# A change to a kernel

A Trainium2 kernel in raw Bass. Each change is traced through the code before it is run; then its result is given, and at the end why.

## The inputs

From the reference program:

~~~python
D_MODEL = 1024
BATCH = 1
SEQ = 512
DEPTH = 2
N_META = 16
S5_WIDTH = 512
S5_GROUP = 16
S5_GROUPS = S5_WIDTH // S5_GROUP
S5_STATE = 64
DT_MIN = 1e-3
DT_MAX = 1e-1
LRU_WIDTH = 512
LRU_HEADS = 8
LRU_HEAD_DIM = LRU_WIDTH // LRU_HEADS
CONV_WIDTH = 4
LRU_C = 8.0
N_BRANCH = 2
D_IN = S5_WIDTH + 2 * LRU_WIDTH + N_BRANCH * D_MODEL
DENSE_FF = 3 * D_MODEL
N_EXPERTS = 8
TOP_K = 2
EXPERT_FF = 3 * D_MODEL // 2
MOE_BLOCK = 256
N_DENSE = (DEPTH + 1) // 2
N_MOE = DEPTH // 2
EPS = 1e-6
kernel_name = "hybrid_s5_rglru_gated_moe_trunk"
~~~

The reference program's inputs, by name, type and shape:

~~~text
x: float32 [1, 512, 1024]
meta_tokens: float32 [16, 1024]
mix_norm: float32 [2, 1024]
w_in: float32 [2, 1024, 3584]
merge_bias: float32 [2, 2048]
s5_lambda_re: float32 [2, 32, 64]
s5_lambda_im: float32 [2, 32, 64]
s5_log_dt: float32 [2, 32]
s5_b_re: float32 [2, 32, 64, 16]
s5_b_im: float32 [2, 32, 64, 16]
s5_c_re: float32 [2, 32, 16, 64]
s5_c_im: float32 [2, 32, 16, 64]
s5_d: float32 [2, 512]
s5_w_glu: float32 [2, 512, 512]
s5_b_glu: float32 [2, 512]
s5_w_proj: float32 [2, 512, 1024]
lru_conv_w: float32 [2, 4, 512]
lru_conv_b: float32 [2, 512]
lru_w_rgate: float32 [2, 8, 64, 64]
lru_b_rgate: float32 [2, 512]
lru_w_igate: float32 [2, 8, 64, 64]
lru_b_igate: float32 [2, 512]
lru_lambda: float32 [2, 512]
lru_w_proj: float32 [2, 512, 1024]
w_out: float32 [2, 1024, 1024]
ffn_norm: float32 [2, 1024]
dense_w_gate: float32 [1, 1024, 3072]
dense_w_up: float32 [1, 1024, 3072]
dense_w_down: float32 [1, 3072, 1024]
router_w: float32 [1, 1024, 8]
router_b: float32 [1, 8]
moe_w_gate: float32 [1, 8, 1024, 1536]
moe_w_up: float32 [1, 8, 1024, 1536]
moe_w_down: float32 [1, 8, 1536, 1024]
final_norm: float32 [1024]
~~~

## The kernel

This version passes the check below. Parts that the changes do not touch are left out, as marked.

~~~python
from contextlib import ExitStack
import concourse.bass as bass
from concourse import mybir
F32 = mybir.dt.float32
F32R = mybir.dt.float32r
ALU = mybir.AluOpType
ACT = mybir.ActivationFunctionType
AX_X = mybir.AxisListType.X
P = 128
D = 1024
DK = D // P
META = 16
T = 512 + META
TH = T // 2
LAYERS = 2
W5 = 512
MT = W5 // P
GROUPS, GC, GS = 32, 16, 64
L = P // GC
NC = T // L
GB = 4
NB = GROUPS // GB
PADW = (2 * L - 1) * GC
SP2 = LAYERS * GROUPS
FF = 1536
FT = FF // P
# ... lines 27 to 32 stand in the diff
RING = 3
U_IN = 28
U_GLU = 2
U_MIX = U_IN + U_GLU + 8 + 8
U_FF = 3 * FT
STEP = 6
UNITS = LAYERS * U_MIX + (2 + EXPERTS) * U_FF
# ... lines 40 to 50 stand in the diff
        def region(nbytes):
            start = cursor[0]
            cursor[0] += (nbytes + 31) // 32 * 32
            return start
        def place(name, shape, dt=F32, at=None):
            n = 4
            for s in shape[1:]:
                n *= s
            if at is None:
                start = region(n)
            else:
                start = at[0]
                at[0] += (n + 31) // 32 * 32
                assert at[0] <= at[1], name
            return nc.alloc_sbuf_tensor_at(name, shape, dt, offset=start)
# ... lines 66 to 68 left out
        def sem(name):
            return ctx.enter_context(nc.semaphore(name))
        H = shared(4 * 2 * DK * T)
        h = H()
# ... lines 73 to 78 stand in the diff
        wh = [place(f"wh{i}", [P, UNIT], F32R) for i in range(RING)]
        wl = [place(f"wl{i}", [P, UNIT], F32R) for i in range(RING)]
        FFR = shared(4 * 2 * FT * T)
        f = FFR()
# ... lines 83 to 110 left out
        by = place("by", [P, GB, GC], at=f)
# ... lines 112 to 116 left out
        LR = shared(4 * (14 * T + T + 3 + 8))
# ... lines 118 to 122 left out
        th = place("th", [P, 2, T], at=f)
        xpad = place("xpad", [P, T + 3], at=f)
        uperm = place("uperm", [P, MT, L, NC], at=[LR()[0] + 4 * 8 * T, LR()[1]])
# ... lines 126 to 137 stand in the diff
        ys = place("ys", [P, 2, GB, NC])
        rs = place("rs", [P, T], at=[LR()[0] + 4 * 8 * T, LR()[1]])
        cols = place("cols", [P, NCOL])
# ... lines 141 to 151 left out
        ones = place("ones", [P, P])
        ident = place("ident", [P, P])
# ... lines 154 to 156 left out
        lg = place("lg", [P, TB, EXPERTS])
        cmp1 = place("cmp1", [P, TB, EXPERTS, EXPERTS], at=[UU()[0], UU()[1]])
        cmp2 = place("cmp2", [P, TB, EXPERTS, EXPERTS], at=[UU()[0] + 4 * TB * 64, UU()[1]])
        rank = place("rank", [P, TB, EXPERTS])
# ... lines 161 to 167 stand in the diff
        raw_landed = [sem(f"raw_landed{i}") for i in range(RING)]
        hi_ready = [sem(f"hi_ready{i}") for i in range(RING)]
        lo_ready = [sem(f"lo_ready{i}") for i in range(RING)]
        unit_done = [sem(f"unit_done{i}") for i in range(RING)]
        acc_free = [sem(f"acc_free{i}") for i in range(2)]
        x_landed, small_landed = sem("x_landed"), sem("small_landed")
        const_ready = sem("const_ready")
        hs_ready, sq_ready, ss_ready, rms_ready = sem("hs_ready"), sem("sq_ready"), sem("ss_ready"), sem("rms_ready")
        hn_ready, xh_ready, xl_ready = sem("hn_ready"), sem("xh_ready"), sem("xl_ready")
# ... lines 177 to 183 left out
        gates_ready = sem("gates_ready")
        pb_landed = [sem("pb_landed0"), sem("pb_landed1")]
        wg_landed = sem("wg_landed")
        m1t_ready, tab_ready, c_ready = sem("m1t_ready"), sem("tab_ready"), sem("c_ready")
        p1_done, p2_done, p3_done = sem("p1_done"), sem("p2_done"), sem("p3_done")
        m_act, m_dve, m2_ready, rot_ready = sem("m_act"), sem("m_dve"), sem("m2_ready"), sem("rot_ready")
        ys_ready, y_out, y_in = sem("ys_ready"), [sem("y_out0"), sem("y_out1")], sem("y_in")
        y1_ready, y1h_ready, y1l_ready = sem("y1_ready"), sem("y1h_ready"), sem("y1l_ready")
# ... lines 192 to 202 stand in the diff
        def use(u, more=0):
            return u % RING, u // RING + more
        def halves(x):
# ... lines 206 to 212 left out
        ff_u = [U_MIX, 2 * U_MIX + 2 * U_FF]
        ff_acc = [ACC_MIX, 2 * ACC_MIX + 2 * ACC_FF]
        ff_e0 = [0, 2]
        ff_n = [2, EXPERTS]
        hs_at_norm = [0, 8, 24, 32, 96]
        def slot_of(k):
            return divmod(k - 4, 3) if k >= 4 else (None, None)
        KIND = [("u", m) for m in range(MT)]
# ... lines 221 to 224 left out
        def _(sp):
            sp.dma_start(cols[:, :], cols_d).then_inc(small_landed, 16)
            for m in range(DK):
                sp.dma_start(hs[:, m, :], xT[:, m, :]).then_inc(x_landed, 16)
            for u in range(RING):
                sp.dma_start(raw[u][:, :], W[u, :, :]).then_inc(raw_landed[u], 16)
            with sp.Fori(1, UNITS // RING) as it:
                for s in range(RING):
                    sp.wait_ge(lo_ready[s], it)
                    sp.dma_start(raw[s][:, :], W[it * RING + s, :, :]).then_inc(raw_landed[s], 16)
            for u in range(UNITS // RING * RING, UNITS):
# ... lines 236 to 245 stand in the diff
            chain = [0]
            def link(ins):
                chain[0] += 1
                ins.then_inc(pool_chain, 1)
                pool.wait_ge(pool_chain, chain[0])
            def tt(out, a, b, op):
                link(g.tensor_tensor(out, a, b, op))
# ... lines 253 to 307 left out
            for k in range(1, 7):
                ar, ai = sqr[:, k - 1, :], sqi[:, k - 1, :]
                tt(t1, ar, ar, ALU.mult)
                tt(t2, ai, ai, ALU.mult)
                tt(t3, ar, ai, ALU.mult)
                tt(sqr[:, k, :], t1, t2, ALU.subtract)
# ... lines 314 to 319 stand in the diff
                for b in range(2):
                    pool.dma_start(pbuf[:, b, :, :], s5m[l, b, :, :, :]).then_inc(pb_landed[b], 16)
                link(g.memset(m1t[:, :, L * GC:PADW], 0.0))
# ... lines 323 to 325 left out
                for b in range(NB):
# ... lines 327 to 366 left out
                    for i in range(1, 7):
# ... lines 368 to 378 left out
                        last = g.tensor_tensor(sinT[:, :, k:k + n], z2, z4, ALU.add)
                        if i < 6:
                            link(last)
# ... lines 382 to 390 stand in the diff
            chain = [0]
            def link(ins):
                chain[0] += 1
                ins.then_inc(act_chain, 1)
                act.wait_ge(act_chain, chain[0])
            def split_hi(u, more=0):
                if isinstance(u, int) and isinstance(more, int) and u + RING * more >= UNITS:
                    return
                s, n = use(u, more)
                act.wait_ge(raw_landed[s], n * 16 + 16)
                if u >= RING:
                    act.wait_ge(unit_done[s], n)
                a.activation(wh[s][:, :], raw[s][:, :], ACT.Copy).then_inc(hi_ready[s], 1)
            def arrived(u, more=0):
                s, n = use(u, more)
                act.wait_ge(unit_done[s], n + 1)
            def norm(i):
                for m in range(DK):
                    if i == 0:
                        act.wait_ge(x_landed, 16 * DK)
                    else:
                        act.wait_ge(hs_ready, hs_at_norm[i] - DK + m + 1)
                    a.activation(hn[:, m, :], hs[:, m, :], ACT.Square).then_inc(sq_ready, 1)
# ... lines 414 to 420 stand in the diff
                    a.activation(xh[:, m, :], hn[:, m, :], ACT.Copy).then_inc(xh_ready, 1)
            def lru_pair(l, q):
                n = l * 2 + q
# ... lines 424 to 560 left out
            def down(u0, e, last):
                more = e * (U_FF // RING)
                for j in range(FT):
                    if not (last and j >= FT - 2):
                        split_hi(u0 + 2 * FT + j + 2, more)
# ... lines 566 to 580 left out
            for l in range(LAYERS):
                if l:
                    for m in range(DK):
                        act.wait_ge(hs_ready, hs_at_norm[2] - DK + m + 1)
                    act.dma_start(hs_d, hs[:, :, :]).then_inc(hs_saved, 16)
# ... lines 586 to 607 stand in the diff
            chain = [0]
            def link(ins):
                chain[0] += 1
                ins.then_inc(dve_chain, 1)
                dve.wait_ge(dve_chain, chain[0])
            def tt(out, a, b, op):
                return v.tensor_tensor(out, a, b, op)
            def split_lo(u, more=0):
                if isinstance(u, int) and isinstance(more, int) and u + RING * more >= UNITS:
                    return
                s, n = use(u, more)
                dve.wait_ge(hi_ready[s], n + 1)
                tt(wl[s][:, :], raw[s][:, :], wh[s][:, :].bitcast(F32), ALU.subtract).then_inc(lo_ready[s], 1)
            def arrived(u, more=0):
# ... lines 622 to 644 stand in the diff
                w = lambda k: col("conv_w", l, 4 * k + m)
                if n == 0:
                    dve.wait_ge(c_ready, 1)
                dve.wait_ge(acc_free[0], mix_acc[l] + 2 + m + 1)
                link(v.tensor_scalar(xc[:, m, :], xpad[:, 0:T], w(0), col("conv_b", l, m), ALU.mult, ALU.add))
                for k in range(1, 4):
                    last = v.scalar_tensor_tensor(out=xc[:, m, :], in0=xpad[:, k:k + T], scalar=w(k),
# ... lines 652 to 775 left out
            def expert(l, u0, e, e_all):
                with dve.Fori(0, 2 * FT // STEP) as it:
                    more = e * (U_FF // RING) + it * (STEP // RING)
                    for i in range(STEP // 2):
# ... lines 780 to 782 left out
                        split_lo(u + 3, more)
                        arrived(u + 1, more)
                        uses = e * ACC_FF + it * (STEP // 2) + (i + ff_acc[l] + 1)
# ... lines 786 to 795 stand in the diff
            def down(l, u0, e, e_all, last):
                more = e * (U_FF // RING)
                for j in range(FT):
# ... lines 799 to 859 left out
            for l in range(LAYERS):
                if l:
                    norm(2)
                    mixer(1)
                    norm(3)
                    k = slice(0, TOK)
# ... lines 866 to 872 stand in the diff
                    tt(cmp1[k], other, mine, ALU.is_gt)
                    link(tt(cmp2[k], other, mine, ALU.is_equal))
# ... lines 875 to 880 stand in the diff
                    link(v.reduce_max(v2[k], gtmp[k], AX_X))
                    tt(v2[k], v2[k], v1[k], ALU.subtract).then_inc(d_ready, 1)
                    dve.wait_ge(ex_ready, 1)
# ... lines 884 to 902 stand in the diff
            def free(s, n):
                if not isinstance(n, int) or n > 0:
                    pe.wait_ge(acc_free[s], n)
            def unit(u, jobs, more=0):
                s, n = use(u, more)
                pe.wait_ge(lo_ready[s], n + 1)
                for k, a, hi, lo, first, last in jobs:
                    w_hi, w_lo = (x[s][:, k * P:(k + 1) * P] for x in (wh, wl))
# ... lines 911 to 916 left out
            def norm(i):
                if i == 0:
                    pe.wait_ge(const_ready, 1)
                for m in range(DK):
                    pe.wait_ge(sq_ready, i * DK + m + 1)
                    for b in range(2):
                        ins = mm(side[:, b, 0:TH], ones[:, :], hn[:, m, b * TH:(b + 1) * TH],
                                 start=m == 0, stop=m == DK - 1)
                ins.then_inc(ss_ready, 1)
# ... lines 926 to 1016 left out
            def down(l, u0, e, e_all):
                more = e * (U_FF // RING)
                for q in range(FT // 3):
                    tiles = [(2 * q + i, k) for i in range(2) for k in range(FT)]
                    for j in range(3):
                        jobs = []
                        for p, (m, k) in enumerate(tiles[8 * j:8 * j + 8]):
                            jobs.append((p, m % 2, fh[:, k, :], fl[:, k, :], k == 0, k == FT - 1))
                        pe.wait_ge(fl_ready, e_all * FT + (8 if q == 0 and j == 0 else FT))
                        for m, k in tiles[8 * j:8 * j + 8]:
                            if k == 0:
                                free(m % 2, e * ACC_FF + (ff_acc[l] + FT + q))
                        unit(u0 + 2 * FT + 3 * q + j, jobs, more)
# ... lines 1030 to 1032 left out
            for l in range(LAYERS):
                if l:
                    norm(2)
# ... lines 1036 to 1054 stand in the diff
                    down(l, ff_u[l], e, e + ff_e0[l])
# ... lines 1056 to 1065 stand in the diff
    return DK * (1, 4)[l]
def xl_mix_end(l):
    return xh_at_mix(l) + DK
def layout(inputs):
    import numpy as np
    a = {k: np.asarray(v) for k, v in inputs.items()}
    arrays = {}
    x = np.concatenate([a["meta_tokens"], a["x"][0]], axis=0)
    tiles = lambda v: np.moveaxis(v.reshape(-1, P, *v.shape[1:]), 0, 1)
    arrays["xT"] = tiles(x.T)
    W = np.empty((UNITS, P, UNIT), np.float32)
    at = [0]
# ... lines 1078 to 1086 left out
        put(np.stack([g, u], axis=1).reshape(-1, P, P))
# ... lines 1088 to 1104 left out
                ffn(a["moe_w_gate"][0, e], a["moe_w_up"][0, e], a["moe_w_down"][0, e])
    assert at[0] == UNITS
    arrays["W"] = W
# ... lines 1108 to 1115 stand in the diff
    cols[:, c:c + LAYERS * n] = np.tile(a["s5_d"].reshape(SP2, GC).T, (L, 1))
    arrays["cols"] = cols
    lam = [np.tile(a[k].reshape(SP2, GS).T, (2, 1)) for k in ("s5_lambda_re", "s5_lambda_im")]
# ... lines 1119 to 1123 left out
    m = np.stack(both, axis=2).reshape(LAYERS, P, 4, NB, GB * GC)
    arrays["s5m"] = m.transpose(0, 3, 1, 2, 4)
    wr, wi = (a[k].reshape(LAYERS, MT, P, LRU_WB).transpose(0, 2, 1, 3) for k in ("lru_w_rgate", "lru_w_igate"))
# ... lines 1127 to 1132 stand in the diff
    from concourse import bacc
    from concourse.bass_utils import run_bass_kernel_spmd
# ... lines 1135 to 1144 stand in the diff
~~~

## The check

Each version is built for the chip and then run in the instruction-level simulator with its race detector on. The run must end, and the outputs must be finite and agree with the reference within bounds. A version can fail by a data race, a semaphore race, a deadlock, NaN or inf, wrong values, a read of memory that it has not written, or a refusal by the build. The simulator fills memory that was never written with NaN and refuses most reads of bytes that still belong to an earlier tile.

## Change 1, to the kernel above

~~~diff
--- before.py
+++ after.py
@@ -27,6 +27,13 @@
 EXPERTS = 8
 TOK = 88
 TB = T // TOK
+S = 216
+SH = S // 2
+QMAX = -(-T // S) - 1
+EXTRA = 2 * T // S
+SLOTS = (EXPERTS + EXTRA) * S
+ZROWS = 8
+U32 = mybir.dt.uint32
 EPS = 1e-6
 LRU_C = 8.0
 UNIT = 8 * P
@@ -40,11 +47,11 @@
 ACC_MIX, ACC_FF = 28, 16
 COLS, _at = {}, 0
 for _name, _n in (("mix_norm", 8), ("ffn_norm", 8), ("merge_bias", 16), ("conv_w", 16), ("conv_b", 4),
-                  ("b_r", 4), ("b_i", 4), ("lam", 4), ("b_glu", 4), ("s5_d", 32), ("final_norm", 4)):
+                  ("b_r", 4), ("b_i", 4), ("lam", 4), ("b_glu", 4), ("s5_d", 32)):
     COLS[_name] = (_at, _n)
     _at += LAYERS * _n
 NCOL = _at
-def build(nc, xT, W, cols_d, s5p, s5m, wg, rw, rb, out, hs_d, u_d, y_d, g_d):
+def build(nc, xT, W, cols_d, s5p, s5m, wg, rw, rb, fg, out, hs_d, u_d, y_d, xg_d, yg_d):
     ctx = ExitStack()
     with ctx:
         cursor = [16512]
@@ -73,6 +80,7 @@
         hs = place("hs", [P, DK, T], at=h)
         hn = place("hn", [P, DK, T], at=h)
         gates = place("gates", [P, 2 * DK, T], at=H())
+        xh_at = cursor[0]
         xh = place("xh", [P, DK, T], F32R)
         xl = place("xl", [P, DK, T], F32R)
         raw = [place(f"raw{i}", [P, UNIT]) for i in range(RING)]
@@ -126,12 +134,12 @@
         f = LR()
         gt = place("gt", [P, 2, T], at=f)
         ft = place("ft", [P, 2, T], at=f)
-        gbc = place("gbc", [P, EXPERTS, T], at=f)
+        f = [LR()[0] + 4 * 12 * T, LR()[1]]
+        zero = place("zero", [P, D], at=f)
         f = LR()
         pp = {n: place("p_" + n, [P, SP2], at=f) for n in
               ("lr", "li", "ldt", "dt", "ang", "k", "red", "red2", "sin", "cos", "mag", "num", "den",
                "rden", "t1", "t2", "t3")}
-        tri = place("tri", [P, EXPERTS, EXPERTS], at=f)
         UU = shared(4 * GROUPS * NC)
         uu = place("uu", [P, GROUPS, NC], at=UU())
         yt = place("yt", [P, MT, L, NC], at=UU())
@@ -161,7 +169,52 @@
         gate = place("gate", [P, TB, EXPERTS])
         gtmp = place("gtmp", [P, TB, EXPERTS])
         v1, v2, ex, g1, g2 = (place(n, [P, TB]) for n in ("v1", "v2", "ex", "g1", "g2"))
-        gT = place("gT", [EXPERTS, T], at=LR())
+        idx = place("idx", [P, 2, TB], U32)
+        tab = place("tab", [P, EXTRA + 1], U32)
+        ssq = place("ssq", [P, TB])
+        f = [xh_at, xh_at + 4 * 2 * DK * T]
+        hn_tok = place("hn_tok", [TOK, TB, D], at=f)
+        f = [xh_at, xh_at + 4 * 2 * DK * T]
+        xgh = place("xgh", [P, DK, S], F32R, at=f)
+        xgl = place("xgl", [P, DK, S], F32R, at=f)
+        f = FFR()
+        fgh = place("fgh", [P, FT, S], F32R, at=f)
+        fgl = place("fgl", [P, FT, S], F32R, at=f)
+        hs_tok = place("hs_tok", [TOK, TB, D], at=f)
+        gmb = place("gmb", [TOK, D], at=f)
+        f = LR()
+        tri = place("tri", [P, EXPERTS, EXPERTS], at=f)
+        tris = place("tris", [P, TOK], at=f)
+        sel1 = place("sel1", [P, TB, EXPERTS], at=f)
+        sel2 = place("sel2", [P, TB, EXPERTS], at=f)
+        mask = place("mask", [P, TB, EXPERTS], at=f)
+        off = place("off", [P, TB + 1, EXPERTS], at=f)
+        pos = place("pos", [P, TB, EXPERTS], at=f)
+        qq = place("qq", [P, TB, EXPERTS], at=f)
+        big = place("big", [P, TB, EXPERTS], at=f)
+        slot = place("slot", [P, TB, EXPERTS], at=f)
+        ev, oneE, extra, incl, ebase, xtmp = (place(n, [P, EXPERTS], at=f) for n in
+                                              ("ev", "oneE", "extra", "incl", "ebase", "xtmp"))
+        iv = place("iv", [P, EXTRA], at=f)
+        oneI = place("oneI", [P, EXTRA], at=f)
+        in1 = place("in1", [P, EXTRA, EXPERTS], at=f)
+        in2 = place("in2", [P, EXTRA, EXPERTS], at=f)
+        tabf = place("tabf", [P, EXTRA + 1], at=f)
+        sf = place("sf", [P, 2, TB], at=f)
+        f = [LR()[0] + 4 * 3 * T, LR()[1]]
+        gx = place("gx", [P, S], at=f)
+        fx = place("fx", [P, S], at=f)
+        xt = place("xt", [SH, 2, D], at=f)
+        f = H()
+        f[0] += 4 * DK * T
+        y_t = place("y_t", [P, DK, S], at=f)
+        ytok = place("ytok", [SH, 2, D], at=f)
+        f = H()
+        ya = place("ya", [TOK, 2, D], at=f)
+        yb = place("yb", [TOK, 2, D], at=f)
+        f = [xh_at, xh_at + 4 * 2 * DK * T]
+        ot = place("ot", [TOK, 2, D], at=f)
+        sqt = place("sqt", [TOK, D], at=f)
         assert cursor[0] <= nc.sbuf_usable_end
         acc = ctx.enter_context(nc.psum_tensor("acc", [P, 2, 2, 512], F32))
         side = ctx.enter_context(nc.psum_tensor("side", [P, 4, 512], F32))
@@ -192,11 +245,19 @@
         sg_ready, y2_ready, y2h_ready, y2l_ready = sem("sg_ready"), sem("y2_ready"), sem("y2h_ready"), sem("y2l_ready")
         mg_ready = sem("mg_ready")
         g_ready, f_ready, fh_ready, fl_ready = sem("g_ready"), sem("f_ready"), sem("fh_ready"), sem("fl_ready")
-        lg_done, gate_ready, gT_done, gT_ready, g_out, g_in, ex_ready, d_ready = (
-            sem(n) for n in ("lg_done", "gate_ready", "gT_done", "gT_ready", "g_out", "g_in", "ex_ready", "d_ready"))
-        out_done = sem("out_done")
+        lg_done, ex_ready, d_ready, mask_ready, pos_done, slot_ready, tab_ready2 = (
+            sem(n) for n in ("lg_done", "ex_ready", "d_ready", "mask_ready", "pos_done", "slot_ready", "table_ready"))
+        zero_set, zeroed, tok_done, hn_tok_ready, hs_tok_ready, scattered, gm_landed = (
+            sem(n) for n in ("zero_set", "zeroed", "tok_done", "hn_tok_ready", "hs_tok_ready", "scattered", "gm_landed"))
+        xt_landed, xt_read, xgh_ready, xgl_ready = (sem(n) for n in ("xt_landed", "xt_read", "xgh_ready", "xgl_ready"))
+        fx_ready, fgh_ready, fgl_ready = sem("fx_ready"), sem("fgh_ready"), sem("fgl_ready")
+        y_tr, ytok_ready, y_stored, tail_free = sem("y_tr"), sem("ytok_ready"), sem("y_stored"), sem("tail_free")
+        ya_in, sum_ready, rms2_ready, sq2_ready, ot_ready = (
+            [sem("ya_in0"), sem("ya_in1")], sem("sum_ready"), sem("rms2_ready"), sem("sq2_ready"), sem("ot_ready"))
+        out_done = [sem("out_done0"), sem("out_done1")]
         act_chain, dve_chain, pool_chain = sem("act_chain"), sem("dve_chain"), sem("pool_chain")
         block = ctx.enter_context(nc.Block())
+        ZDMAS = -(-SLOTS // P) - (-EXTRA * S // P)
         def col(name, layer, tile):
             at, n = COLS[name]
             return cols[:, at + layer * n + tile:at + layer * n + tile + 1]
@@ -236,10 +297,22 @@
                 s, n = use(u)
                 sp.wait_ge(lo_ready[s], n)
                 sp.dma_start(raw[s][:, :], W[u, :, :]).then_inc(raw_landed[s], 16)
-            for m in range(DK):
-                sp.wait_ge(hn_ready, 4 * DK + m + 1)
-                sp.dma_start(out[:, m, :], hn[:, m, :]).then_inc(out_done, 16)
-            sp.wait_ge(out_done, 16 * DK)
+            sp.wait_ge(tab_ready2, 1)
+            n_extra = sp.value_load(tab[0:1, 0:1], min_val=0, max_val=EXTRA)
+            with sp.If(n_extra > 0):
+                with sp.Fori(0, n_extra) as i:
+                    e = sp.value_load(tab[0:1, bass.ds(i + 1, 1)], min_val=0, max_val=EXPERTS - 1)
+                    with sp.Fori(0, U_FF // RING) as it:
+                        for j in range(RING):
+                            s, n = use(UNITS + j, i * (U_FF // RING) + it)
+                            sp.wait_ge(lo_ready[s], n)
+                            sp.dma_start(raw[s][:, :], W[e * U_FF + it * RING + (ff_u[1] + j), :, :])\
+                              .then_inc(raw_landed[s], 16)
+            for t in range(TB):
+                sp.wait_ge(ot_ready, t + 1)
+                sp.dma_start(out[t * TOK:(t + 1) * TOK, :], ot[:, t % 2, :]).then_inc(out_done[t % 2], 16)
+            for i in range(2):
+                sp.wait_ge(out_done[i], 16 * TB // 2)
         @block.gpsimd
         def _(pool):
             g = nc.gpsimd
@@ -314,6 +387,15 @@
                 tt(sqi[:, k, :], t3, t3, ALU.add)
             for l in range(LAYERS):
                 if l:
+                    pool.wait_ge(hs_ready, hs_at_norm[1])
+                    link(g.memset(zero[:, :], 0.0))
+                    for z in range(0, SLOTS, P):
+                        n = min(P, SLOTS - z)
+                        pool.dma_start(xg_d[z:z + n, :], zero[0:n, :]).then_inc(zeroed, 16)
+                    for z in range(EXPERTS * S, SLOTS, P):
+                        n = min(P, SLOTS - z)
+                        pool.dma_start(yg_d[z:z + n, :], zero[0:n, :]).then_inc(zeroed, 16)
+                    pool.wait_ge(zeroed, ZDMAS * 16)
                     pool.wait_ge(hs_ready, hs_at_norm[2])
                 for r in range(2):
                     pool.dma_start(gw[:, r, :, :], wg[l, :, r, :, :]).then_inc(wg_landed, 16)
@@ -382,9 +464,41 @@
                     last.then_inc(tab_ready, 1)
                     pool.wait_ge(tab_ready, done + 1)
             pool.wait_ge(xl_ready, 5 * DK)
+            pool.dma_start(gmb[:, :], fg).then_inc(gm_landed, 16)
+            link(g.memset(tris[:, :], 1.0))
+            link(g.affine_select(out=tris[:, :], in_=tris[:, :], compare_op=ALU.is_gt, fill=0.0, base=0,
+                                 pattern=[[1, TOK]], channel_multiplier=-1))
             link(g.memset(tri[:, :, :], 1.0))
             g.affine_select(out=tri[:, :, :], in_=tri[:, :, :], compare_op=ALU.is_gt, fill=0.0, base=0,
                             pattern=[[1, EXPERTS], [-1, EXPERTS]], channel_multiplier=0).then_inc(const_ready, 1)
+            pool.wait_ge(zeroed, ZDMAS * 16)
+            pool.wait_ge(slot_ready, 1)
+            for t in range(TB):
+                pool.wait_ge(hn_tok_ready, t + 1)
+                for k in range(2):
+                    pool.indirect_dma_start(xg_d, bass.IndirectOffsetOnAxis(ap=idx[0:TOK, k, t:t + 1], axis=0),
+                                            hn_tok[:, t, :], None).then_inc(scattered, 16)
+            pool.wait_ge(scattered, 2 * TB * 16)
+            def rows(d, b):
+                return d[bass.ds(b * S, S), :].rearrange("(h p) c -> p h c", h=2)
+            pool.dma_start(xt[:, :, :], xg_d[0:S, :].rearrange("(h p) c -> p h c", h=2)).then_inc(xt_landed, 16)
+            with pool.Fori(1, EXPERTS) as b:
+                pool.wait_ge(xt_read, b)
+                pool.dma_start(xt[:, :, :], rows(xg_d, b)).then_inc(xt_landed, 16)
+            pool.wait_ge(tab_ready2, 1)
+            n_extra = pool.value_load(tab[0:1, 0:1], min_val=0, max_val=EXTRA)
+            with pool.If(n_extra > 0):
+                with pool.Fori(0, n_extra) as i:
+                    pool.wait_ge(xt_read, i + EXPERTS)
+                    pool.dma_start(xt[:, :, :], rows(xg_d, i + EXPERTS)).then_inc(xt_landed, 16)
+            pool.wait_ge(y_stored, (n_extra + (EXPERTS + 1)) * 16)
+            for t in range(TB):
+                if t >= 2:
+                    pool.wait_ge(sum_ready, t - 1)
+                for k, dst in ((0, ya), (1, yb)):
+                    pool.indirect_dma_start(dst[:, t % 2, :], None, yg_d,
+                                            bass.IndirectOffsetOnAxis(ap=idx[0:TOK, k, t:t + 1], axis=0))\
+                        .then_inc(ya_in[t % 2], 16)
         @block.scalar
         def _(act):
             a = nc.scalar
@@ -414,7 +528,7 @@
                 act.wait_ge(ss_ready, i + 1)
                 link(a.activation(halves(rs[:, :]), side[:, 0:2, 0:TH], ACT.Copy, scale=1.0 / D))
                 a.activation(rs[:, :], rs[:, :], ACT.Sqrt, bias=EPS).then_inc(rms_ready, 1)
-                if i == 4:
+                if i == 3:
                     return
                 for m in range(DK):
                     act.wait_ge(hn_ready, i * DK + m + 1)
@@ -586,22 +700,76 @@
                     norm(2)
                     mixer(1)
                     norm(3)
-                    act.wait_ge(d_ready, 1)
-                    a.activation(ex[0:TOK, :], v2[0:TOK, :], ACT.Exp).then_inc(ex_ready, 1)
-                    act.wait_ge(gT_done, 1)
-                    for i in range(2):
-                        link(a.activation(gT[:, i * TH:(i + 1) * TH], side[0:EXPERTS, 1 + i, 0:TH], ACT.Copy))
-                    act.dma_start(g_d, gT[:, :]).then_inc(g_out, 16)
-                    act.wait_ge(g_out, 16)
-                    act.wait_ge(mg_ready, 2 * DK)
-                    act.dma_start(gbc[:, :, :], g_d.partition_broadcast(P)).then_inc(g_in, 16)
+                    continue
                 with act.Fori(0, ff_n[l] - 1) as e:
                     expert(l, ff_u[l], e, e + ff_e0[l])
                     down(ff_u[l], e, False)
                 e = ff_n[l] - 1
                 expert(l, ff_u[l], e, e + ff_e0[l])
-                down(ff_u[l], e, l == LAYERS - 1)
-            norm(4)
+                down(ff_u[l], e, False)
+            act.wait_ge(mg_ready, 2 * DK)
+            act.wait_ge(d_ready, 1)
+            a.activation(ex[0:TOK, :], v2[0:TOK, :], ACT.Exp).then_inc(ex_ready, 1)
+            for t in range(TB):
+                act.wait_ge(tok_done, t + 1)
+                a.activation(hn_tok[:, t, :].rearrange("p (b c) -> p b c", b=2), side[0:TOK, 0:2, :],
+                             ACT.Copy).then_inc(hn_tok_ready, 1)
+            a.nop().then_inc(y_stored, 16)
+            def gather_hi(b):
+                act.wait_ge(xt_read, b + 1)
+                for c in range(4):
+                    a.activation(xgh[:, 2 * c:2 * c + 2, :], side[:, c, 0:2 * S].rearrange("p (m s) -> p m s", m=2),
+                                 ACT.Copy).then_inc(xgh_ready, 1)
+            def moe_block(b, nxt, ahead):
+                more, u0 = b * (U_FF // RING), ff_u[1]
+                def hi(i, extra=0):
+                    if ahead or i < U_FF:
+                        split_hi(u0 + i, more + extra)
+                with act.Fori(0, 2 * FT // STEP) as it:
+                    inner = it * (STEP // RING)
+                    for i in range(STEP // 2):
+                        m = it * (STEP // 2) + i
+                        split_hi(u0 + 2 * i + 2, more + inner)
+                        arrived(u0 + 2 * i, more + inner)
+                        a.activation(gx[:, :], acc[:, 0, 0, 0:S], ACT.Silu).then_inc(acc_free[0], 1)
+                        split_hi(u0 + 2 * i + 3, more + inner)
+                        act.wait_ge(fx_ready, b * FT + m + 1)
+                        a.activation(fgh[:, m, :], fx[:, :], ACT.Copy).then_inc(fgh_ready, 1)
+                for j in range(FT):
+                    hi(2 * FT + j + 2)
+                    if j == 1 and nxt:
+                        gather_hi(b + 1)
+                    if j in (7, FT - 1):
+                        rows_back(b, 0 if j == 7 else 1)
+            def rows_back(b, c):
+                act.wait_ge(y_tr, 2 * b + c + 1)
+                if c == 0:
+                    act.wait_ge(y_stored, b * 16 + 16)
+                a.activation(ytok[:, :, c * 512:(c + 1) * 512], side[0:SH, 2 * c:2 * c + 2, :],
+                             ACT.Copy).then_inc(ytok_ready, 1)
+                if c == 1:
+                    act.wait_ge(ytok_ready, 2 * b + 2)
+                    act.dma_start(yg_d[bass.ds(b * S, S), :].rearrange("(h p) c -> p h c", h=2),
+                                  ytok[:, :, :]).then_inc(y_stored, 16)
+            gather_hi(0)
+            with act.Fori(0, EXPERTS - 1) as b:
+                moe_block(b, True, True)
+            moe_block(EXPERTS - 1, False, False)
+            act.wait_ge(tab_ready2, 1)
+            n_extra = act.value_load(tab[0:1, 0:1], min_val=0, max_val=EXTRA)
+            with act.If(n_extra > 0):
+                with act.Fori(0, n_extra) as i:
+                    b = i + EXPERTS
+                    for j in range(2):
+                        split_hi(ff_u[1] + j, b * (U_FF // RING))
+                    gather_hi(b)
+                    moe_block(b, False, False)
+            for t in range(TB):
+                act.wait_ge(sum_ready, t + 1)
+                a.activation(sqt[:, :], hs_tok[:, t, :], ACT.Square, accum_out=ssq[0:TOK, t:t + 1]).then_inc(sq2_ready, 1)
+                act.wait_ge(sq2_ready, t + 1)
+                a.activation(ssq[0:TOK, t:t + 1], ssq[0:TOK, t:t + 1], ACT.Sqrt, scale=1.0 / D, bias=EPS)\
+                    .then_inc(rms2_ready, 1)
         @block.vector
         def _(dve):
             v = nc.vector
@@ -622,23 +790,19 @@
                 s, n = use(u, more)
                 dve.wait_ge(unit_done[s], n + 1)
             def norm(i):
-                name, layer = (("mix_norm", 0), ("ffn_norm", 0), ("mix_norm", 1), ("ffn_norm", 1), ("final_norm", 0))[i]
+                name, layer = (("mix_norm", 0), ("ffn_norm", 0), ("mix_norm", 1), ("ffn_norm", 1))[i]
                 dve.wait_ge(rms_ready, i + 1)
                 link(v.reciprocal(rs[:, :], rs[:, :]))
                 def lower(m):
                     dve.wait_ge(xh_ready, xh_at_norm(i) + m + 1)
                     tt(xl[:, m, :], hn[:, m, :], xh[:, m, :].bitcast(F32), ALU.subtract).then_inc(xl_ready, 1)
                 for m in range(DK):
-                    if i < 4:
-                        g = col(name, layer, m)
-                    else:
-                        at = COLS["final_norm"][0]
-                        g = cols[:, at + m:at + m + 1]
+                    g = col(name, layer, m)
                     v.scalar_tensor_tensor(out=hn[:, m, :], in0=hs[:, m, :], scalar=g, in1=rs[:, :],
                                            op0=ALU.mult, op1=ALU.mult).then_inc(hn_ready, 1)
-                    if m and i < 4:
+                    if m and i < 3:
                         lower(m - 1)
-                if i < 4:
+                if i < 3:
                     lower(DK - 1)
             def conv(l, m):
                 n = l * MT + m
@@ -786,10 +950,7 @@
                         dve.wait_ge(acc_free[0], uses)
                         tt(halves(ft[:, 0, :]), halves(gt[:, 0, :]), acc[:, 1, :, 0:TH], ALU.mult).then_inc(acc_free[1], 1)
                         dve.wait_ge(acc_free[1], uses)
-                        if l:
-                            tt(ft[:, 0, :], ft[:, 0, :], gbc[:, e, :], ALU.mult).then_inc(f_ready, 1)
-                        else:
-                            v.nop().then_inc(f_ready, 1)
+                        v.nop().then_inc(f_ready, 1)
                         dve.wait_ge(fh_ready, e_all * FT + m + 1)
                         tt(fl[:, m, :], ft[:, 0, :], fh[:, m, :].bitcast(F32), ALU.subtract).then_inc(fl_ready, 1)
                         dve.wait_ge(fl_ready, e_all * FT + m + 1)
@@ -866,7 +1027,7 @@
                     dve.wait_ge(lg_done, 1)
                     dve.wait_ge(const_ready, 4)
                     w3, w4 = [TOK, TB, EXPERTS], [TOK, TB, EXPERTS, EXPERTS]
-                    link(tt(lg[k, :, :], side[k, 0, 0:TB * EXPERTS].rearrange("p (t e) -> p t e", t=TB),
+                    link(tt(lg[k, :, :], acc[k, 0, 0, 0:TB * EXPERTS].rearrange("p (t e) -> p t e", t=TB),
                             rbs[k, :].unsqueeze(1).to_broadcast(w3), ALU.add))
                     mine = lg[k, :, :].unsqueeze(3).to_broadcast(w4)
                     other = lg[k, :, :].unsqueeze(2).to_broadcast(w4)
@@ -875,6 +1036,9 @@
                     link(tt(cmp2[k], cmp2[k], tri[k].unsqueeze(1).to_broadcast(w4), ALU.mult))
                     link(tt(cmp1[k], cmp1[k], cmp2[k], ALU.add))
                     link(v.reduce_sum(rank[k], cmp1[k], AX_X))
+                    v.tensor_scalar(sel1[k], rank[k], 0.0, 0.0, ALU.is_equal, ALU.add)
+                    link(v.tensor_scalar(sel2[k], rank[k], 1.0, 0.0, ALU.is_equal, ALU.add))
+                    tt(mask[k], sel1[k], sel2[k], ALU.add).then_inc(mask_ready, 1)
                     v.reduce_max(v1[k], lg[k], AX_X)
                     link(v.tensor_scalar(gtmp[k], rank[k], 0.0, -1e30, ALU.is_equal, ALU.mult))
                     link(tt(gtmp[k], gtmp[k], lg[k], ALU.add))
@@ -884,19 +1048,123 @@
                     link(v.tensor_scalar(g1[k], ex[k], 1.0, 0.0, ALU.add, ALU.add))
                     link(v.reciprocal(g1[k], g1[k]))
                     link(tt(g2[k], g1[k], ex[k], ALU.mult))
-                    v.tensor_scalar(gate[k], rank[k], 0.0, 0.0, ALU.is_equal, ALU.add)
-                    link(v.tensor_scalar(gtmp[k], rank[k], 1.0, 0.0, ALU.is_equal, ALU.add))
-                    tt(gate[k], gate[k], g1[k].unsqueeze(2).to_broadcast(w3), ALU.mult)
-                    link(tt(gtmp[k], gtmp[k], g2[k].unsqueeze(2).to_broadcast(w3), ALU.mult))
-                    tt(gate[k], gate[k], gtmp[k], ALU.add).then_inc(gate_ready, 1)
-                    dve.wait_ge(g_in, 16)
+                    continue
                 with dve.Fori(0, ff_n[l] - 1) as e:
                     expert(l, ff_u[l], e, e + ff_e0[l])
                     down(l, ff_u[l], e, e + ff_e0[l], False)
                 e = ff_n[l] - 1
                 expert(l, ff_u[l], e, e + ff_e0[l])
-                down(l, ff_u[l], e, e + ff_e0[l], l == LAYERS - 1)
-            norm(4)
+                down(l, ff_u[l], e, e + ff_e0[l], False)
+            for t in range(TB):
+                dve.wait_ge(tok_done, t + 1)
+                v.tensor_copy(hs_tok[:, t, :].rearrange("p (b c) -> p b c", b=2), side[0:TOK, 2:4, :])\
+                    .then_inc(hs_tok_ready, 1)
+            w8, wi = [TOK, TB, EXPERTS], [TOK, EXTRA, EXPERTS]
+            v.memset(oneE[k], 1.0)
+            v.memset(oneI[k], 1.0)
+            link(v.memset(off[k, 0, :], 0.0))
+            v.tensor_tensor_scan(ev[k], oneE[k], oneE[k], -1.0, ALU.mult, ALU.add)
+            link(v.tensor_tensor_scan(iv[k], oneI[k], oneI[k], -1.0, ALU.mult, ALU.add))
+            dve.wait_ge(pos_done, 1)
+            counts = acc[k, 1, 1, 0:TB * EXPERTS].rearrange("p (t e) -> p t e", t=TB)
+            for t in range(TB):
+                link(tt(off[k, t + 1, :], off[k, t, :], counts[:, t, :], ALU.add))
+            before = acc[k, 1, 0, 0:TB * EXPERTS].rearrange("p (t e) -> p t e", t=TB)
+            link(tt(pos[k], before, off[k, 0:TB, :], ALU.add))
+            def steps(out, tmp, x):
+                link(v.tensor_scalar(out, x, float(S), 0.0, ALU.is_ge, ALU.add))
+                for q in range(2, QMAX + 1):
+                    link(v.tensor_scalar(tmp, x, float(q * S), 0.0, ALU.is_ge, ALU.add))
+                    link(tt(out, out, tmp, ALU.add))
+            link(v.tensor_scalar(xtmp[k], off[k, TB, :], 1.0, 0.0, ALU.subtract, ALU.add))
+            steps(extra[k], ebase[k], xtmp[k])
+            link(v.tensor_tensor_scan(incl[k], oneE[k], extra[k], 0.0, ALU.mult, ALU.add))
+            link(tt(ebase[k], incl[k], extra[k], ALU.subtract))
+            steps(qq[k], slot[k], pos[k])
+            link(v.tensor_scalar(big[k], pos[k], float(S), 0.0, ALU.is_ge, ALU.add))
+            link(tt(xtmp[k], ebase[k], ev[k], ALU.subtract))
+            link(v.tensor_scalar(xtmp[k], xtmp[k], float(EXPERTS - 1), 0.0, ALU.add, ALU.add))
+            link(tt(slot[k], qq[k], xtmp[k].unsqueeze(1).to_broadcast(w8), ALU.add))
+            link(tt(slot[k], slot[k], big[k], ALU.mult))
+            link(tt(slot[k], slot[k], ev[k].unsqueeze(1).to_broadcast(w8), ALU.add))
+            link(tt(slot[k], slot[k], qq[k], ALU.subtract))
+            link(v.scalar_tensor_tensor(out=slot[k].rearrange("p t e -> p (t e)"),
+                                        in0=slot[k].rearrange("p t e -> p (t e)"), scalar=float(S),
+                                        in1=pos[k].rearrange("p t e -> p (t e)"), op0=ALU.mult, op1=ALU.add))
+            tt(qq[k], slot[k], sel1[k], ALU.mult)
+            link(tt(big[k], slot[k], sel2[k], ALU.mult))
+            v.reduce_sum(sf[k, 0, :], qq[k], AX_X)
+            link(v.reduce_sum(sf[k, 1, :], big[k], AX_X))
+            v.tensor_copy(idx[k], sf[k]).then_inc(slot_ready, 1)
+            ib = iv[k].unsqueeze(2).to_broadcast(wi)
+            tt(in1[k], ib, ebase[k].unsqueeze(1).to_broadcast(wi), ALU.is_ge)
+            link(tt(in2[k], ib, incl[k].unsqueeze(1).to_broadcast(wi), ALU.is_lt))
+            link(tt(in1[k], in1[k], in2[k], ALU.mult))
+            link(tt(in1[k], in1[k], ev[k].unsqueeze(1).to_broadcast(wi), ALU.mult))
+            v.tensor_copy(tabf[k, 0:1], incl[k, EXPERTS - 1:EXPERTS])
+            link(v.reduce_sum(tabf[k, 1:EXTRA + 1], in1[k], AX_X))
+            v.tensor_copy(tab[k], tabf[k]).then_inc(tab_ready2, 1)
+            def gather_lo(b):
+                for c in range(4):
+                    dve.wait_ge(xgh_ready, b * 4 + c + 1)
+                    tt(xgl[:, 2 * c:2 * c + 2, :], side[:, c, 0:2 * S].rearrange("p (m s) -> p m s", m=2),
+                       xgh[:, 2 * c:2 * c + 2, :].bitcast(F32), ALU.subtract).then_inc(xgl_ready, 1)
+            def moe_block(b, nxt, ahead):
+                more, u0 = b * (U_FF // RING), ff_u[1]
+                with dve.Fori(0, 2 * FT // STEP) as it:
+                    inner = it * (STEP // RING)
+                    for i in range(STEP // 2):
+                        m = it * (STEP // 2) + i
+                        split_lo(u0 + 2 * i + 2, more + inner)
+                        split_lo(u0 + 2 * i + 3, more + inner)
+                        arrived(u0 + 2 * i + 1, more + inner)
+                        uses = b * ACC_FF + it * (STEP // 2) + (i + ff_acc[1] + 1)
+                        dve.wait_ge(acc_free[0], uses)
+                        tt(fx[:, :], gx[:, :], acc[:, 1, 0, 0:S], ALU.mult).then_inc(acc_free[1], 1)
+                        dve.wait_ge(acc_free[1], uses)
+                        v.nop().then_inc(fx_ready, 1)
+                        dve.wait_ge(fgh_ready, b * FT + m + 1)
+                        tt(fgl[:, m, :], fx[:, :], fgh[:, m, :].bitcast(F32), ALU.subtract).then_inc(fgl_ready, 1)
+                        dve.wait_ge(fgl_ready, b * FT + m + 1)
+                for j in range(FT):
+                    if ahead or j < FT - 2:
+                        split_lo(u0 + 2 * FT + j + 2, more)
+                    if j % 3:
+                        m = 2 * (j // 3) + (j % 3 - 1)
+                        arrived(u0 + 2 * FT + j, more)
+                        v.tensor_copy(y_t[:, m, :], acc[:, m % 2, 0, 0:S]).then_inc(acc_free[m % 2], 1)
+                    if j == 1 and nxt:
+                        gather_lo(b + 1)
+            gather_lo(0)
+            with dve.Fori(0, EXPERTS - 1) as b:
+                moe_block(b, True, True)
+            moe_block(EXPERTS - 1, False, False)
+            dve.wait_ge(tab_ready2, 1)
+            n_extra = dve.value_load(tab[0:1, 0:1], min_val=0, max_val=EXTRA)
+            with dve.If(n_extra > 0):
+                with dve.Fori(0, n_extra) as i:
+                    b = i + EXPERTS
+                    for j in range(2):
+                        split_lo(ff_u[1] + j, b * (U_FF // RING))
+                    gather_lo(b)
+                    moe_block(b, False, False)
+            dve.wait_ge(gm_landed, 16)
+            def normed(t):
+                dve.wait_ge(rms2_ready, t + 1)
+                link(v.reciprocal(ssq[k, t:t + 1], ssq[k, t:t + 1]))
+                if t >= 2:
+                    dve.wait_ge(out_done[t % 2], 16 * (t // 2))
+                v.scalar_tensor_tensor(out=ot[:, t % 2, :], in0=hs_tok[:, t, :], scalar=ssq[k, t:t + 1],
+                                       in1=gmb[:, :], op0=ALU.mult, op1=ALU.mult).then_inc(ot_ready, 1)
+            for t in range(TB):
+                dve.wait_ge(ya_in[t % 2], 32 * (t // 2 + 1))
+                link(v.scalar_tensor_tensor(out=hs_tok[:, t, :], in0=ya[:, t % 2, :], scalar=g1[k, t:t + 1],
+                                            in1=hs_tok[:, t, :], op0=ALU.mult, op1=ALU.add))
+                v.scalar_tensor_tensor(out=hs_tok[:, t, :], in0=yb[:, t % 2, :], scalar=g2[k, t:t + 1],
+                                       in1=hs_tok[:, t, :], op0=ALU.mult, op1=ALU.add).then_inc(sum_ready, 1)
+                if t:
+                    normed(t - 1)
+            normed(TB - 1)
         @block.tensor
         def _(pe):
             mm = nc.tensor.matmul
@@ -1036,19 +1304,28 @@
                     mixer(1)
                     norm(3)
                     pe.wait_ge(hn_ready, 4 * DK)
-                    pe.wait_ge(rms_ready, 4)
                     pe.wait_ge(prep_pool, 16 * 5)
                     for t in range(TB):
                         for k in range(DK):
-                            ins = mm(side[0:TOK, 0, t * EXPERTS:(t + 1) * EXPERTS], hn[:, k, t * TOK:(t + 1) * TOK],
+                            ins = mm(acc[0:TOK, 0, 0, t * EXPERTS:(t + 1) * EXPERTS], hn[:, k, t * TOK:(t + 1) * TOK],
                                      rws[:, k, :], start=k == 0, stop=k == DK - 1)
                     ins.then_inc(lg_done, 1)
-                    pe.wait_ge(gate_ready, 1)
                     for t in range(TB):
-                        at = t % 3 * TOK
-                        ins = mm(side[0:EXPERTS, 1 + t // 3, at:at + TOK], gate[0:TOK, t, :], ident[0:TOK, 0:TOK],
-                                 start=True, stop=True)
-                    ins.then_inc(gT_done, 1)
+                        if t:
+                            pe.wait_ge(hn_tok_ready, t)
+                            pe.wait_ge(hs_tok_ready, t)
+                        if t == 1:
+                            pe.wait_ge(mask_ready, 1)
+                            sel = mask[0:TOK, :, :].rearrange("p t e -> p (t e)")
+                            mm(acc[0:TOK, 1, 0, 0:TB * EXPERTS], tris[0:TOK, :], sel, start=True, stop=True)
+                            mm(acc[0:TOK, 1, 1, 0:TB * EXPERTS], ones[0:TOK, 0:TOK], sel, start=True, stop=True)\
+                                .then_inc(pos_done, 1)
+                        for src, bank in ((hn, 0), (hs, 2)):
+                            for m in range(DK):
+                                ins = nc.tensor.transpose(side[0:TOK, bank + m // 4, m % 4 * P:(m % 4 + 1) * P],
+                                                          src[:, m, t * TOK:(t + 1) * TOK], ident[:, :])
+                        ins.then_inc(tok_done, 1)
+                    continue
                 pe.wait_ge(xl_ready, xl_at_norm(2 * l + 1) + DK)
                 with pe.Fori(0, ff_n[l] - 1) as e:
                     expert(l, ff_u[l], e, e + ff_e0[l])
@@ -1056,10 +1333,74 @@
                 e = ff_n[l] - 1
                 expert(l, ff_u[l], e, e + ff_e0[l])
                 down(l, ff_u[l], e, e + ff_e0[l])
-            norm(4)
+            def slot_unit(u, jobs, more):
+                s, n = use(u, more)
+                pe.wait_ge(lo_ready[s], n + 1)
+                for k, a, hi, lo, first, last in jobs:
+                    w_hi, w_lo = (x[s][:, k * P:(k + 1) * P] for x in (wh, wl))
+                    mm(acc[:, a, 0, 0:S], w_hi, hi, start=first, stop=False)
+                    mm(acc[:, a, 0, 0:S], w_hi, lo, start=False, stop=False)
+                    ins = mm(acc[:, a, 0, 0:S], w_lo, hi, start=False, stop=last)
+                ins.then_inc(unit_done[s], 1)
+            def turn_rows(b):
+                pe.wait_ge(xt_landed, b * 16 + 16)
+                for m in range(DK):
+                    for h in range(2):
+                        at = m % 2 * S + h * SH
+                        ins = nc.tensor.transpose(side[:, m // 2, at:at + SH], xt[:, h, m * P:(m + 1) * P],
+                                                  ident[0:SH, 0:SH])
+                ins.then_inc(xt_read, 1)
+            def moe_block(b, nxt):
+                more, u0 = b * (U_FF // RING), ff_u[1]
+                pe.wait_ge(xgl_ready, b * 4 + 4)
+                with pe.Fori(0, 2 * FT // STEP) as it:
+                    inner = it * (STEP // RING)
+                    for i in range(STEP):
+                        if i % 2 == 0:
+                            free(0, b * ACC_FF + it * (STEP // 2) + (i // 2 + ff_acc[1]))
+                        else:
+                            pe.wait_ge(acc_free[1], b * ACC_FF + it * (STEP // 2) + (i // 2 + ff_acc[1]))
+                        slot_unit(u0 + i, [(k, i % 2, xgh[:, k, :], xgl[:, k, :], k == 0, k == DK - 1)
+                                           for k in range(DK)], more + inner)
+                for q in range(FT // 3):
+                    tiles = [(2 * q + i, k) for i in range(2) for k in range(FT)]
+                    for j in range(3):
+                        pe.wait_ge(fgl_ready, b * FT + (8 if q == 0 and j == 0 else FT))
+                        here = tiles[8 * j:8 * j + 8]
+                        for m, k in here:
+                            if k == 0:
+                                free(m % 2, b * ACC_FF + (ff_acc[1] + FT + q))
+                        slot_unit(u0 + 2 * FT + 3 * q + j,
+                                  [(p, m % 2, fgh[:, k, :], fgl[:, k, :], k == 0, k == FT - 1)
+                                   for p, (m, k) in enumerate(here)], more)
+                        if q == 0 and j == 1 and nxt:
+                            turn_rows(b + 1)
+                        if 3 * q + j in (7, FT - 1):
+                            c = 0 if 3 * q + j == 7 else 1
+                            pe.wait_ge(xgl_ready, b * 4 + (8 if nxt else 4))
+                            for i in range(2):
+                                pe.wait_ge(acc_free[i], b * ACC_FF + (ff_acc[1] + FT + 2 * c + 2))
+                            for h in range(2):
+                                for m in range(4):
+                                    ins = nc.tensor.transpose(side[0:SH, 2 * c + h, m * P:(m + 1) * P],
+                                                              y_t[:, 4 * c + m, h * SH:(h + 1) * SH], ident[:, :])
+                            ins.then_inc(y_tr, 1)
+            turn_rows_first = lambda: (pe.wait_ge(hn_tok_ready, TB), pe.wait_ge(hs_tok_ready, TB), turn_rows(0))
+            turn_rows_first()
+            with pe.Fori(0, EXPERTS - 1) as b:
+                moe_block(b, True)
+            moe_block(EXPERTS - 1, False)
+            pe.wait_ge(tab_ready2, 1)
+            n_extra = pe.value_load(tab[0:1, 0:1], min_val=0, max_val=EXTRA)
+            with pe.If(n_extra > 0):
+                with pe.Fori(0, n_extra) as i:
+                    b = i + EXPERTS
+                    pe.wait_ge(ytok_ready, b * 2)
+                    turn_rows(b)
+                    moe_block(b, False)
 LRU_WB = 64
 def xh_at_norm(i):
-    return DK * (0, 2, 3, 5)[i]
+    return DK * (0, 2, 3)[i]
 def xl_at_norm(i):
     return xh_at_norm(i)
 def xh_at_mix(l):
@@ -1108,8 +1449,7 @@
     cols = np.empty((P, NCOL), np.float32)
     for name, key in (("mix_norm", "mix_norm"), ("ffn_norm", "ffn_norm"), ("merge_bias", "merge_bias"),
                       ("conv_w", "lru_conv_w"), ("conv_b", "lru_conv_b"), ("b_r", "lru_b_rgate"),
-                      ("b_i", "lru_b_igate"), ("lam", "lru_lambda"), ("b_glu", "s5_b_glu"),
-                      ("final_norm", "final_norm")):
+                      ("b_i", "lru_b_igate"), ("lam", "lru_lambda"), ("b_glu", "s5_b_glu")):
         c, n = COLS[name]
         cols[:, c:c + LAYERS * n] = a[key].reshape(-1, P).T
     c, n = COLS["s5_d"]
@@ -1127,6 +1467,7 @@
     arrays["wg"] = np.stack([wr, wi], axis=2)
     arrays["rw"] = tiles(a["router_w"][0])
     arrays["rb"] = np.broadcast_to(a["router_b"], (P, EXPERTS))
+    arrays["fg"] = np.broadcast_to(a["final_norm"], (TOK, D))
     return {"in_" + k: np.ascontiguousarray(v) for k, v in arrays.items()}
 def kernel(**inputs):
     import numpy as np
@@ -1135,10 +1476,10 @@
     arrays = layout(inputs)
     nc = bacc.Bacc("TRN2", target_bir_lowering=False, num_devices=1)
     args = [nc.dram_tensor(k, v.shape, F32, kind="ExternalInput").ap() for k, v in arrays.items()]
-    out = nc.dram_tensor("out_0", (P, DK, T), F32, kind="ExternalOutput").ap()
+    out = nc.dram_tensor("out_0", (T, D), F32, kind="ExternalOutput").ap()
     scratch = [nc.dram_tensor(n, s, F32).ap() for n, s in
                (("hs_d", (P, DK, T)), ("u_d", (GROUPS, GC, L, NC)), ("y_d", (GROUPS, GC, L, NC)),
-                ("g_d", (EXPERTS, T)))]
+                ("xg_d", (SLOTS, D)), ("yg_d", (SLOTS, D)))]
     build(nc, *args, out, *scratch)
     r = run_bass_kernel_spmd(nc, [arrays], core_ids=[0]).results[0]["out_0"]
-    return np.ascontiguousarray(np.moveaxis(r, 1, 0).reshape(D, T).T[None, META:])
+    return np.ascontiguousarray(r[None, META:])
~~~

### Trace

1. The diff in order.
 - Constants: S=216, SH=108, QMAX=2, EXTRA=1056//216=4, SLOTS=12*216=2592.
 - `final_norm` leaves `cols`; `fg` is a new input; `xg_d`, `yg_d` replace `g_d`.
 - SBUF: `zero`, `tri`, `tris`, router temporaries, `gx`, `fx`, `xt` in LR; `hn_tok`, `xgh`, `xgl`, `ot`, `sqt` over xh/xl; `fgh`, `fgl`, `hs_tok`, `gmb` in FFR; `y_t`, `ytok`, `ya`, `yb` in H; `idx`, `tab`, `ssq` new.
 - New semaphores, `ZDMAS`.
 - SP: optional extra weight units, then six output stores.
 - Pool: zeroing, `gmb`, `tris`, scatter, block loads, gathers.
 - ACT, DVE, PE: norm(3) stops early, norm(4) goes, token transposes, slot blocks, optional blocks, final norm.
 - Layout and output shape.

2. Aliased space. FFR is 50688 bytes; fgh 10368 + fgl 10368 + hs_tok 24576 + gmb 4096 = 49408. LR is 4*(15*528+11)=31724; `zero` spans 25344..29440. The router temporaries sum to 2784, under 6336; gx, fx, xt end at 16256, below rs at 16896. H is 33792; y_t and ytok end at 32000, and ya, yb end at 16384, below y_t at 16896. hn_tok 24576 fits 33792. Permanent growth is about 128 bytes less the removed columns. Fits.

3. `ZDMAS`: ceil(2592/128)=21, and `-(-864//128)`=7, so 28. The loops issue 21 and 7 (1728..2592). The wait matches. `zero` is memset after `hs_ready` 8, in dense layer 0, where gt/ft lie at 0..4T and rs at 8T. Does layer 1 write the 12T range before the DMAs finish reading? Pool issues layer 1's `wg` only after `zeroed`; the owner of 12T is `th`, and its wait is in left-out lines, so nothing printed shows a conflict.

4. `gmb` and `tris` are written after `xl_ready` 40: 8 for norm 0, 8 mix, 8, 8, 8 mix of layer 1. That is the last mixer split. What the merge still reads at LR 0..608 or FFR 45312.. is left out. PE reads `tris` after `mask_ready`, DVE gave that after `const_ready` 4, whose last increment follows the linked `tris` writes. affine_select keeps i-p>0, so `tris` gives a strict prefix count.

5. Removed waits. `rms_ready` 4 leaves PE, yet `hn_ready` 4*DK follows it on DVE. `xh_at_norm(3)` is gone: ACT returns at i==3, DVE calls `lower` only for i<3, PE `continue`s before `xl_at_norm(3)`. Closed.

6. Router logits now use acc bank (0,0). Prior accumulator readers made hs, hence hn_ready 32. The prefix counts go to banks (1,0) and (1,1), each a single start matmul. DVE reads all three before `gather_lo(0)`, and block 0 on PE waits `xgl_ready` 4. No bank overlap.

7. Token transposes: t=0 writes side 0..3; t=1 waits hn_tok_ready 1, hs_tok_ready 1 and mask_ready. ACT gets to t=0 after d_ready and ex; DVE needs ex_ready, then g2, then tok_done 1. DVE emits mask before the exchange, so no cycle. At t=5 the waits are 5 and 5; before block rows both are 6.

8. Slot arithmetic. Scan with initial -1 gives ev=0..7. extra=floor((c-1)/216), capped by QMAX=2 since c≤528. For q>0: (q + ebase - e + 7)+e = 8+ebase+q-1; minus q, times 216, plus pos lands at block*216+pos-216q. For q=0: e*216+pos. Four extras suffice: sum floor((c-1)/216) ≤ 1056/216. The table row is e where ebase≤i<incl. Dependent DVE operations carry `link`; unlinked ones (`qq`, `sf[k,0]`, `ev`) precede a linked one on a FIFO engine before their reader. Indices are distinct, satisfying the Trainium skill's DMA page rule on scatter indices, which must be unique within one DMA. Are the twelve unordered scatters colliding? All rows differ across DMAs too, since (expert, pos) is unique.

9. Weight ring. UNITS=92+360=452; ff_u[1]=164, 164+288=452. SP's extras: `use(452+j)` gives slots 2,0,1 with n=150,151,151; unit 449 was slot 2's 150th, so lo_ready[2]≥150 is exact. ACT/DVE use 164+j with +96: 164//3=54, n=150. Same. Block 7 with ahead False splits up to i=35 on both engines (ACT i<36; DVE j<10). Loop trips b=0..6 go on to i=37, which are the next block's 0 and 1.

10. Block loop, expert part. First trip m=0: PE needs acc_free 88 = 28+32+28. ACT Silu into gx; DVE multiplies, waits its own acc_free[1], then nop raises fx_ready 1. ACT writes fgh and the next gx only past that wait. fx is overwritten after fgh_ready. Last m=11 of block 7: uses=112+11+89=212, and 88+128=216 total after four down copies. Consistent.

11. Down part. Tile 0 completes in unit 25, tile 1 in 26; DVE copies at j%3=1 and 2. PE at unit 31 waits FT+2 frees, tiles 0..3; at unit 35 FT+4. `turn_rows(b+1)` after unit 25 writes side 0..3: could ACT still read banks 2,3 for rows of b-1? fgl_ready b*12+12 before unit 25 depends on fgh after those reads on the ACT FIFO. Closed for the loop; extra blocks wait ytok_ready 2b. Before y transposes PE waits xgl_ready b*4+8, so both engines have left side. The gather reads bank c on DVE only after ACT finished bank c.

12. Deadlock try at j=1: ACT splits 27 (needs unit 24), then waits xt_read b+2; PE reaches turn_rows after unit 25, already split. Pool's load waited xt_read b+1. At j=7: ACT splits 33, waits y_tr 2b+1; PE needs units up to 31, all split. At j=11: unit 35 was split at j=9. No cycle.

13. `y_stored`: nop gives 16; b=0 waits 16, b=1 waits 32, with DMA 1 not yet issued, so only one combination meets it. Pool waits (9+n_extra)*16, all stores. Every row of yg_d is stored or zeroed. xt_landed and xt_read alternate singly: loads 0..7 then i+8.

14. Final phase. `ya_in[t%2]` gains 32 per t; t=2 is issued after sum_ready 1, so the wait at 32 cannot be met by later DMAs. ya covers dead hs bytes. ACT squares hs_tok into sqt over dead xgh; PE matmuls completed before y_tr. `ssq` is squared, waited, rooted, then inverted on DVE after rms2_ready t+1. ot slot reuse waits out_done 16*(t//2); SP ends at 48 each. Rows t*88 cover 528.

15. Operands: transposes are fp32 to fp32 in PSUM, at most 512 columns within a bank; Pool touches SBUF and DRAM only; indirect DMAs come from Pool; xgh, fgh are F32R written by ACT, as the matmul reads them. `ytok` banks 2c+h hold column half c of token half h, matching its destination.

16. Weighing. No printed line shows a fault. The riskiest new access is `turn_rows(b+1)` writing side banks that ACT read for the previous block, closed by `pe.wait_ge(fgl_ready, b * FT + (8 if q == 0 and j == 0 else FT))`. The residual risk is early writing of `gmb`, `tris` and `zero` over mixer buffers whose lines are left out. The forecast is a pass.

Verdict before the run: it passes the check (chance of passing: 75 in 100).

### Result

The version passed the check.

## Why change 1 passed

A near version failed with a semaphore race:

~~~text
SemaphoreRace: DVE (I-6423) waits for semaphore $205 out_done >= 16, which can be met by SP (I-329) (incremented it to 16) and also by SP (I-331) (incremented it to 32): on hardware the wait may pass after either.
~~~

From that version to this one:

~~~diff
--- before.py
+++ after.py
@@ -255,5 +255,5 @@
         ya_in, sum_ready, rms2_ready, sq2_ready, ot_ready = (
             [sem("ya_in0"), sem("ya_in1")], sem("sum_ready"), sem("rms2_ready"), sem("sq2_ready"), sem("ot_ready"))
-        out_done = sem("out_done")
+        out_done = [sem("out_done0"), sem("out_done1")]
         act_chain, dve_chain, pool_chain = sem("act_chain"), sem("dve_chain"), sem("pool_chain")
         block = ctx.enter_context(nc.Block())
@@ -311,6 +311,7 @@
             for t in range(TB):
                 sp.wait_ge(ot_ready, t + 1)
-                sp.dma_start(out[t * TOK:(t + 1) * TOK, :], ot[:, t % 2, :]).then_inc(out_done, 16)
-            sp.wait_ge(out_done, 16 * TB)
+                sp.dma_start(out[t * TOK:(t + 1) * TOK, :], ot[:, t % 2, :]).then_inc(out_done[t % 2], 16)
+            for i in range(2):
+                sp.wait_ge(out_done[i], 16 * TB // 2)
         @block.gpsimd
         def _(pool):
@@ -1153,5 +1154,5 @@
                 link(v.reciprocal(ssq[k, t:t + 1], ssq[k, t:t + 1]))
                 if t >= 2:
-                    dve.wait_ge(out_done, 16 * (t - 1))
+                    dve.wait_ge(out_done[t % 2], 16 * (t // 2))
                 v.scalar_tensor_tensor(out=ot[:, t % 2, :], in0=hs_tok[:, t, :], scalar=ssq[k, t:t + 1],
                                        in1=gmb[:, :], op0=ALU.mult, op1=ALU.mult).then_inc(ot_ready, 1)
~~~

The easiest place to break is reuse of the two `ot` slots. SP issues a store of `ot[:, t % 2, :]` for each t, and two stores can be in flight together. `normed(2)` overwrites slot 0, so it must know that store 0 has finished.

In the near version all stores raised one `out_done`. DVE waited for `16 * (t - 1)`, which is 16 at t=2. Store 1 may already be issued by then, since it needs only `ot_ready` 2. The message says exactly this: `out_done >= 16` can be met by SP (I-329) or SP (I-331). The rule is in the message, and the Trainium skill's DMA page agrees: two DMAs in flight on one semaphore let increments from the second fill the first's count, so here each slot gets its own.

Here `dve.wait_ge(out_done[t % 2], 16 * (t // 2))` counts only stores of the same slot. At t=2 it waits for 16 on `out_done[0]`. Store 2, the next to raise it, needs `ot_ready` 3, which DVE raises only after that wait. At t=4 the target is 32, from stores 0 and 2 alone; odd t is the same on `out_done[1]`. Three stores per slot give SP's final 48 on each.

On a chip. No chip run of this version is shown, and a pass in the simulator leaves that open.

The trace in hindsight. The forecast was right. Step 14 touched the deciding place: "ot slot reuse waits out_done 16*(t//2)" and "SP ends at 48 each". It left out the parity index and did not show that no other store can meet the wait, though it made that argument for `ya_in` in the same step. Step 16 named `turn_rows(b+1)` as riskiest instead, a real and well closed concern.

One detail is false. Step 14 puts `sqt` over dead xgh, but `ot` takes the first 8192 bytes at `xh_at` and xgh only the first 6912, so `sqt` (8192..12288) lies over xgl (6912..13824). The PE matmuls that read xgl are finished by then too, so the conclusion stands. Steps 3 and 4 rested on left-out lines for the bytes under `zero`, `gmb` and `tris`; step 4 also relied on a `const_ready` count of 4 whose other increments are unseen. The pass settles those doubts for the simulator only.

To carry over. When a change stores from alternating buffer slots with DMAs that can overlap, check that the wait before reusing a slot counts that slot's DMAs, and that each DMA on that semaphore which it does not count is issued after the wait passes or after the DMAs it counts have completed.
